# A change to a kernel

A Trainium2 kernel in Tile. Each change is traced through the code before it is run; then its result is given, and at the end why.

## The inputs

From the reference program:

~~~python
D_MODEL = 1024
BATCH = 1
SEQ = 512
DEPTH = 2
GRID_W = 64
HEAD_DIM = 64
NA_HEADS = D_MODEL // 128
NA_WIDTH = NA_HEADS * HEAD_DIM
NA_KH_MAX = 8
NA_KW = 16
GQA_HEADS = D_MODEL // 128
GQA_KV_HEADS = max(1, GQA_HEADS // 4)
GQA_WIDTH = GQA_HEADS * HEAD_DIM
GQA_KV_WIDTH = GQA_KV_HEADS * HEAD_DIM
Q_BLOCK = 128
ROPE_THETA = 10000.0
ROPE_AXIS_DIM = HEAD_DIM // 2
SG_WIDTH = D_MODEL // 2
SG_GROUPS = SG_WIDTH // HEAD_DIM
SG_CHUNK = 128
N_BRANCH = 3
LN_EPS = 1e-5
RMS_EPS = 1e-6
DEEPNORM_ALPHA = (2.0 * DEPTH) ** 0.25
DEEPNORM_BETA = (8.0 * DEPTH) ** -0.25
IN_SPLITS = (NA_WIDTH, NA_WIDTH, NA_WIDTH, NA_WIDTH,
             GQA_WIDTH, GQA_KV_WIDTH, GQA_KV_WIDTH, GQA_WIDTH,
             SG_WIDTH, SG_WIDTH, SG_WIDTH,
             N_BRANCH * D_MODEL)
IN_WIDTH = 4 * NA_WIDTH + 2 * GQA_WIDTH + 2 * GQA_KV_WIDTH + 3 * SG_WIDTH + N_BRANCH * D_MODEL
DEPTH_2 = 1
FOX_HEADS = 8
FOX_HEAD_DIM = 64
FOX_WIDTH = FOX_HEADS * FOX_HEAD_DIM
SSD_HEADS = 8
def setup_inputs(seed=0):
    out = dict(first_inputs(seed))
    for name, value in second_inputs(seed + 1).items():
        if name != "x":
            out[name + "_2"] = value
    return out
def setup_inputs(seed=0):
    import zlib
    import numpy as np
    out = dict(_drawn_inputs(seed))
    spreads = {}
    factors = {'b_in': 3.345,
     'na_rpb': 8.0,
     'q_norm_g': 8.0,
     'k_norm_g': 8.0,
     'sg_ln_g': 8.0,
     'sg_ln_b': 8.0,
     'sg_b': 8.0,
     'fox_f_bias_2': 2.712}
    for name, (base, spread) in spreads.items():
        noise = np.random.default_rng([zlib.crc32(name.encode()), seed]).standard_normal(out[name].shape)
        drawn = base * np.exp(spread * noise) if base else spread * noise
        out[name] = __import__('jax').numpy.asarray(drawn.astype(out[name].dtype))
    for name, factor in factors.items():
        out[name] = (out[name] * factor).astype(out[name].dtype)
    return out
~~~

## The kernel

This version passes the check below. Parts that the changes do not touch are left out, as marked.

~~~python
from collections import deque
from contextlib import ExitStack
import numpy as np
import concourse.bass as bass
import concourse.tile as tile
from concourse import mybir
F32 = mybir.dt.float32
F32R = mybir.dt.float32r
BF16 = mybir.dt.bfloat16
I32 = mybir.dt.int32
AF = mybir.ActivationFunctionType
ALU = mybir.AluOpType
AX = mybir.AxisListType
PSUM = bass.MemoryType.PSUM
DRAM = bass.MemoryType.DRAM
P = 128
S = 512
NEG = -1e30
LO = (0, 8, 24, 32)
class Net:
    def __init__(self, ctx, tc, a, out, dump=None, upto=99):
        self.tc, self.nc, self.a, self.out = tc, tc.nc, a, out
# ... lines 23 to 25 left out
        self.cp = ctx.enter_context(tc.tile_pool(name="const", bufs=1))
        self.sb = ctx.enter_context(tc.tile_pool(name="sb", bufs=1))
        self.wp = ctx.enter_context(tc.tile_pool(name="wp", bufs=4))
        self.sm = ctx.enter_context(tc.tile_pool(name="sm", bufs=6))
        self.ps = ctx.enter_context(tc.tile_pool(name="ps", bufs=1, space=PSUM))
        self.dr = ctx.enter_context(tc.tile_pool(name="dr", bufs=1, space=DRAM))
# ... lines 32 to 34 left out
    def nm(self, s):
        self.n += 1
        return f"{s}_{self.n}"
    def b2(self, dt=F32, shape=(P, 512)):
        return self.sb.tile(list(shape), dt, tag="b2", name=self.nm("b2"), bufs=NB2)
    def ld(self, shape=(P, 512)):
        return self.sb.tile(list(shape), F32, tag="ld", name=self.nm("ld"), bufs=NLD)
    def tmp(self, shape=(P, 512)):
        return self.sb.tile(list(shape), F32, tag="tmp", name=self.nm("tmp"), bufs=NTMP)
    def psum(self, tag, shape=(P, 512)):
        return self.ps.tile(list(shape), F32, tag=tag, name=self.nm("ps" + tag), bufs=PSB[tag])
    def small(self, w, dt=F32):
        return self.sm.tile([P, w], dt, tag=f"sm{w}", name=self.nm("sm"))
    def d(self, key, ap):
        if key in self.dump:
            self.nc.sync.dma_start(self.dump[key], ap)
    def load_w(self, src):
        nc, n = self.nc, src.shape[-1]
        hi = self.wp.tile([P, 1088], F32R, tag="whi", name=self.nm("wh"), bufs=NW)
        lo = self.wp.tile([P, 1088], F32R, tag="wlo", name=self.nm("wl"), bufs=NW)
        for o in range(0, min(n, 1024), 512):
            c = slice(o, n if o else min(n, 512))
            raw = self.wp.tile([P, 576], F32, tag="raw", name=self.nm("wr"), bufs=NR)[:, :c.stop - o]
            nc.sync.dma_start(raw, src[:, c])
            nc.scalar.copy(hi[:, c], raw)
            eng = nc.gpsimd if self.lo_gp[self.nlo % len(self.lo_gp)] else nc.vector
            eng.tensor_tensor(lo[:, c], raw, hi[:, c].bitcast(F32), op=ALU.subtract)
            self.nlo += 1
        return hi, lo
    def split(self, src, scale=None):
        nc = self.nc
        hi, lo = self.b2(F32R), self.b2(F32R)
        if scale is None:
            nc.scalar.copy(hi, src)
            nc.vector.tensor_tensor(lo, src, hi.bitcast(F32), op=ALU.subtract)
        else:
            nc.scalar.mul(hi, src, scale)
            nc.vector.scalar_tensor_tensor(lo, src, scale, hi.bitcast(F32), op0=ALU.mult, op1=ALU.subtract)
        return hi, lo
    def mm3(self, ps, ws, xs, first=True, last=True):
        n = len(ws)
        mm = self.nc.tensor.matmul
        for k, ((wh, wl), (xh, xl)) in enumerate(zip(ws, xs)):
            mm(ps, wh, xh, start=(first and k == 0), stop=False)
            mm(ps, wh, xl, start=False, stop=False)
            mm(ps, wl, xh, start=False, stop=(last and k == n - 1))
    def fm(self, src, w=None):
        hi, lo = w or self.load_w(src)
        ps = self.psum("mm")
        self.mm3(ps, [(hi[:, k * P:k * P + P], lo[:, k * P:k * P + P]) for k in range(8)],
                 [(self.xh[:, k], self.xl[:, k]) for k in range(8)])
        return ps
    def fm2(self, srcs):
        ws = [self.load_w(s) for s in srcs]
        pss = [self.psum("mm") for _ in srcs]
        for c in (slice(0, 256), slice(256, 512)):
            for (hi, lo), ps in zip(ws, pss):
                self.mm3(ps[:, c], [(hi[:, k * P:k * P + P], lo[:, k * P:k * P + P]) for k in range(8)],
                         [(self.xh[:, k, c], self.xl[:, k, c]) for k in range(8)])
        return pss
    def tm(self, srcs, use):
        for _ in self.jobs([self.tm_job(srcs, use)]):
            pass
    def jobs(self, js, ahead=2):
        held, i = deque(), 0
        for srcs, body in js:
            while i < len(js) and (not held or sum(len(js[k][0]) for k in range(i - len(held), i + 1)) <= ahead + 1):
                held.append([self.load_w(s) for s in js[i][0]])
                i += 1
            yield from body(held[0])
            held.popleft()
    def fm_job(self, src, use):
        def body(ws):
            hi, lo = ws[0]
            ps = self.psum("mm")
            xs = [(self.xh[:, k], self.xl[:, k]) for k in range(8)]
            ws = [(hi[:, k * P:k * P + P], lo[:, k * P:k * P + P]) for k in range(8)]
            for k in range(0, 8, 2):
                self.mm3(ps, ws[k:k + 2], xs[k:k + 2], k == 0, k == 6)
                if k == 6:
                    use(ps)
                yield
        return [src], body
    def tm_job(self, srcs, use):
        def body(un):
            m = 8 // len(srcs)
            n = srcs[0].shape[-1] // m
            ws = [(hi[:, k * n:k * n + n], lo[:, k * n:k * n + n]) for hi, lo in un for k in range(m)]
            for t in range(4):
                xs = [(self.xh[:, k, t * P:t * P + P], self.xl[:, k, t * P:t * P + P]) for k in range(8)]
                ps = self.psum("mm", (P, n))
                for k in range(0, 8, m):
                    self.mm3(ps, xs[k:k + m], ws[k:k + m], k == 0, k == 8 - m)
                    if k == 8 - m:
                        use(t, ps)
                    yield
        return srcs, body
    def fill(self, n=1, drain=False):
        while self.queue and (n > 0 or drain):
            try:
                next(self.queue[0])
                n -= 1
            except StopIteration:
                self.queue.popleft()
    def bc(self, off, n=512):
        t = self.ld()
        self.nc.sync.dma_start(t[:, :n], self.a["rows"][:, off:off + n].to_broadcast([P, n]))
        return t
    def row(self, name, n, part=0):
        return self.bc(self.a["roff"][name] + part, n)
    def col(self, name, i=0, n=1):
        o = self.a["coff"][name] + i
        return self.cols[:, o:o + n]
    def load_x(self, t):
        for i in range(2):
            self.nc.sync.dma_start(self.acc[2 * t + i], self.a["x"][t * P:t * P + P, i * 512:i * 512 + 512])
    def consts(self):
        nc, a, cp = self.nc, self.a, self.cp
        self.acc = [cp.tile([P, 512], F32, name=f"acc{i}") for i in range(8)]
        self.hd = self.dr.tile([S, 1024], F32, name="hd")
# ... lines 155 to 157 left out
        for _ in range(20):
            nc.tensor.matmul(self.psum("mm"), z[:, :P], z, start=True, stop=True)
        gb = [self.row("ln_in_" + n, 512, 512 * i) for i in range(2) for n in "gb"]
        self.ln_in = gb[::2], gb[1::2]
        self.ident = cp.tile([P, P], F32, name="ident")
        nc.sync.dma_start(self.ident, a["ident"])
        self.mhalf = cp.tile([P, 16], F32, name="mhalf")
        nc.vector.memset(self.mhalf, -0.5)
    def consts2(self):
        nc, a, cp = self.nc, self.a, self.cp
        nco = a["cols"].shape[1]
        self.cols = cp.tile([P, nco], F32, name="cols")
        nc.sync.dma_start(self.cols, a["cols"])
        self.hcols = cp.tile([P, nco], F32, name="hcols")
        nc.vector.tensor_scalar(self.hcols, self.cols, 0.5, None, op0=ALU.mult)
        self.ecols = cp.tile([P, 8], F32, name="ecols")
        for l in range(2):
            nc.vector.tensor_scalar(self.ecols[:, 4 * l:4 * l + 4], self.col(f"b{l}", 0, 4), 0.125, None, op0=ALU.mult)
        def bf(name, shape):
            st = self.ld(shape=(P, shape[1]))
            nc.sync.dma_start(st[:shape[0], :shape[1]], a[name])
            t = cp.tile(list(shape), BF16, name=name + "b")
            nc.vector.tensor_copy(t, st[:shape[0], :shape[1]])
            return t
        self.namask = cp.tile([P, 3, 32], F32, name="namask")
        nc.sync.dma_start(self.namask, a["namask"])
        self.causal = bf("causal", (P, P))
        self.causalT = bf("causalT", (P, 512))
        self.ones = cp.tile([P, 1], F32, name="ones")
        nc.vector.memset(self.ones, 1.0)
    def hcol(self, name, i=0, n=1):
        o = self.a["coff"][name] + i
        return self.hcols[:, o:o + n]
    def ln_tok(self, t, pre, g, b, alpha, add, keep, warm=0):
        nc = self.nc
        m = 4 if alpha is None else 2
        w = 1024 // m
        st = self.sm.tile([P, 4, 6], F32, tag="bnst", name=self.nm("bnst"))[:, :m]
        for i in range(m):
            nc.vector.bn_stats(st[:, i], pre[i * 2 // m][:, i * w % 512:i * w % 512 + w])
        mv = self.small(2)
        nc.vector.bn_aggr(mv, st)
        ve = self.small(1)
        nc.vector.tensor_scalar(ve, mv[:, 1:2], 1e-5, None, op0=ALU.add)
        rs = self.small(1)
        nc.gpsimd.tensor_tensor(rs, ve, self.mhalf[:, :1], op=ALU.pow)
        hs = []
        for i in range(2):
            h = self.b2()
            nc.vector.scalar_tensor_tensor(h, pre[i], mv[:, 0:1], g[i], op0=ALU.subtract, op1=ALU.mult)
            nc.vector.scalar_tensor_tensor(h, h, rs, b[i], op0=ALU.mult, op1=ALU.add)
            hs.append(h)
        if alpha is None:
            return hs
        for i in range(2):
# ... lines 213 to 218 left out
        for _ in range(warm):
            nc.tensor.matmul(self.psum("mm"), self.ident, hs[1], start=True, stop=True)
        for i in range(2):
            nc.scalar.mul(pre[i], hs[i], alpha)
            if add is not None:
                nc.gpsimd.tensor_tensor(pre[i], pre[i], add[i], op=ALU.add)
            if not keep:
                nc.sync.dma_start(self.hd[t * P:t * P + P, i * 512:i * 512 + 512], pre[i])
    def pre(self, t):
        return self.acc[2 * t:2 * t + 2]
    def load_h(self):
        for t in range(4):
            for i in range(2):
                self.nc.sync.dma_start(self.acc[2 * t + i], self.hd[t * P:t * P + P, i * 512:i * 512 + 512])
    def new_x(self):
        self.xh = self.sb.tile([P, 8, S], F32R, tag="xh", name=self.nm("xh"))
        self.xl = self.sb.tile([P, 8, S], F32R, tag="xl", name=self.nm("xl"))
    def rows2(self, name):
        return [self.row(name, 512, 512 * i) for i in range(2)]
    def softmax(self, src, mx, n, scale):
        nc = self.nc
        nm = self.small(1)
        nc.vector.tensor_scalar(nm, mx, -scale, None, op0=ALU.mult)
        e = self.b2()
        sm = self.small(1)
        nc.scalar.activation(e[:, :n], src, AF.Exp, bias=nm, scale=scale, accum_out=sm)
        r = self.small(1)
        nc.vector.reciprocal(r, sm)
        return e, r
    def weights_T(self, e, n):
        nc = self.nc
        pt = self.psum("t", (P, 4, P))
        for i in range(n):
            nc.tensor.transpose(pt[:, i], e[:, i * P:i * P + P], self.ident)
        pe = self.b2(shape=(P, 4, P))
        nc.scalar.copy(pe[:, :n], pt[:, :n])
        return pe
    def heads_q(self, src, scale=1.0):
        nc, out = self.nc, []
        for s in range(2):
            r, o = slice(64 * s, 64 * s + 64), slice(64 - 64 * s, 128 - 64 * s)
            q = self.b2(F32R)
            nc.scalar.mul(q[r], src[r], scale)
            nc.vector.scalar_tensor_tensor(q[o], src[r], scale, q[r].bitcast(F32), op0=ALU.mult, op1=ALU.subtract)
            out.append(q)
        return out
    def heads_k(self, src):
        nc, out = self.nc, []
        for s in range(2):
            r, o = slice(64 * s, 64 * s + 64), slice(64 - 64 * s, 128 - 64 * s)
            k, lo = self.b2(F32R), self.b2(F32R)
            nc.scalar.copy(k[r], src[r])
            nc.scalar.copy(k[o], src[r])
            nc.vector.tensor_tensor(lo[r], src[r], k[r].bitcast(F32), op=ALU.subtract)
            nc.scalar.copy(lo[o], lo[r].bitcast(F32))
            out.append((k, lo))
        return out
    def z_gate(self, bias_name, bi, out):
        nc = self.nc
        def use(ps):
            t = self.tmp()
            nc.scalar.activation(t, ps, AF.Tanh, bias=self.hcol(bias_name, bi), scale=0.5)
            nc.scalar.activation(out, ps, AF.Identity, bias=self.col(bias_name, bi))
            nc.vector.scalar_tensor_tensor(out, t, 1.0, out, op0=ALU.add, op1=ALU.mult)
        return use
    def gqa(self, l, zs):
# ... lines 285 to 302 left out
        add = self.rows2("b_out0") if l == 0 else None
        def kv(t, ps):
            nc.vector.tensor_tensor(k4[:, t], ps[:, :P], bk[:, :P], op=ALU.add)
            v, pv = vs[t // 2][:, t % 2], ps[:, P:256].rearrange("p (g d) -> p g d", g=2)
            nc.scalar.copy(v[:, ::3], pv)
            nc.vector.tensor_tensor(v[:, 1:3], pv, v[:, ::3].bitcast(F32), op=ALU.subtract)
        def qq(c):
            def use(t, ps):
                nc.vector.tensor_tensor(q4[t][:, c * 256:c * 256 + 256], ps, bq[:, c * 256:c * 256 + 256], op=ALU.add)
            return use
# ... lines 313 to 330 left out
        def norm_rope(u, tc_, ts_, split):
# ... lines 332 to 341 left out
            A, B = self.b2(shape=sh), self.b2(shape=sh)
# ... lines 343 to 345 left out
            if split == "k":
                A, B = (x.rearrange("p t g d -> p (t g) d") for x in (A, B))
# ... lines 348 to 363 left out
        def rot(t):
            return norm_rope(q4[t].rearrange("p (h d) -> p h d", d=64),
                             tabs[0][:, t, None].to_broadcast([P, 8, 64]), tabs[0][:, 4 + t, None].to_broadcast([P, 8, 64]), "q")
# ... lines 367 to 391 left out
        def weights(i):
            t, h = steps[i]
            ps = self.psum("s")
            q = qT[h // 4][:, (h % 4) * P:(h % 4) * P + P]
            g = h // 4
            nc.tensor.matmul(ps, q, kT[g][0], start=True, stop=False)
            nc.tensor.matmul(ps, q, kT[g][1], start=False, stop=True)
            mx = self.small(1)
            nc.vector.reduce_max(mx, ps, axis=AX.X)
            e, r = self.softmax(ps, mx, 512, 0.125)
            nc.gpsimd.tensor_scalar(e, e, r, None, op0=ALU.mult)
            return e
        def turn(i):
            pt = self.psum("t", (P, 2, 2, P))
            for k in range(2):
                for s in range(2):
                    o = (2 * (i % 2) + k) * P
                    nc.tensor.transpose(pt[:, k, s], es[i - i % 2 + s][:, o:o + P], self.ident)
            hi, lo = (self.b2(F32R, (P, 2, 2 * P)) for _ in range(2))
            pt = pt.rearrange("p k s q -> p k (s q)")
            nc.scalar.copy(hi, pt)
            nc.vector.tensor_tensor(lo, pt, hi.bitcast(F32), op=ALU.subtract)
            return hi, lo
        def values(i):
            g, (hi, lo), cols = steps[i][1] // 4, pes.pop(i), po[:, steps[i][1] // 4]
            for k in range(2):
                v, n = vs[i % 2][:, k, 2 * g:2 * g + 2].rearrange("p x d -> p (x d)"), 2 * (i % 2) + k
                nc.tensor.matmul(cols, v, hi[:, k], start=(n == 0), stop=False)
                nc.tensor.matmul(cols, v, lo[:, k], start=False, stop=(n == 3))
        def gate(t, i):
            y = self.b2(shape=(P, 2, P))
            for g in range(2):
                r, o = slice(64 * g, 64 * g + 64), slice(64 - 64 * g, 128 - 64 * g)
                yr = y[r].rearrange("p s q -> p (s q)")
                nc.scalar.copy(yr, po[o, g])
                nc.vector.scalar_tensor_tensor(yr, po[r, g], self.col(f"gvb{l}")[r], yr, op0=ALU.add, op1=ALU.add)
            for s in range(2):
                z = zs[i + s][:, t * P:t * P + P]
                nc.gpsimd.tensor_tensor(z, y[:, s], z, op=ALU.mult)
# ... lines 431 to 457 left out
        def sgv(t, ps):
            if not rows:
                rows.extend(self.row(f"sg{l}", 512, 512 * i) for i in range(3))
            vb, vg, vo = rows
            nc.vector.tensor_tensor(sv[t], ps, vb, op=ALU.add)
            st, mv, ve, rs = self.small(6), self.small(2), self.small(1), self.small(1)
            nc.vector.bn_stats(st, sv[t])
            nc.vector.bn_aggr(mv, st)
            nc.vector.tensor_scalar(ve, mv[:, 1:2], 1e-5, None, op0=ALU.add)
            nc.gpsimd.tensor_tensor(rs, ve, self.mhalf[:, :1], op=ALU.pow)
            nc.vector.scalar_tensor_tensor(sv[t], sv[t], mv[:, 0:1], vg, op0=ALU.subtract, op1=ALU.mult)
            nc.vector.scalar_tensor_tensor(sv[t], sv[t], rs, vo, op0=ALU.mult, op1=ALU.add)
        def nav(t, ps):
            v = self.tmp()
            nc.scalar.copy(v, ps)
            nc.sync.dma_start(vd[t * P:t * P + P], v)
        def ug(gp):
            def use(ps):
                nc.vector.scalar_tensor_tensor(uz[gp], ps, self.col(f"b{l}", 26 + gp), uz[gp], op0=ALU.add, op1=ALU.mult)
            return use
# ... lines 478 to 506 left out
    def na(self, l, vd):
# ... lines 508 to 510 left out
        def qj(hp):
            def use(ps):
                qf = self.tmp()
                nc.scalar.activation(qf.rearrange("p (j r c) -> p r j c", j=4, r=8), ps.rearrange("p (r j c) -> p r j c", j=4, r=8),
                                     AF.Identity, bias=self.ecols[:, 4 * l + hp:4 * l + hp + 1], scale=0.125)
                qs[hp] = self.heads_q(qf)
            return self.fm_job(fm[hp], use)
        def kj(hp):
            def use(ps):
                kf = self.tmp()
                nc.scalar.activation(kf.rearrange("p (c r) -> p r c", r=8), ps.rearrange("p (r c) -> p r c", r=8),
                                     AF.Identity, bias=self.col(f"b{l}", 4 + hp))
                kzs[hp] = self.heads_k(kf)
            return self.fm_job(fm[4 + hp], use)
        def zj(hp):
            def use(ps):
                ys[hp] = self.b2()
                self.z_gate(f"b{l}", 12 + hp, ys[hp])(ps)
            return self.fm_job(fm[8 + hp], use)
# ... lines 530 to 536 left out
        def load(hp):
# ... lines 538 to 545 left out
            for s in range(2):
                t = self.ld(shape=(P, 48, 8))
                nc.sync.dma_start(t, a[f"rpb{l}"][2 * hp + s])
                bts[hp].append(t)
        def bias(i):
            if i == len(steps):
                return
            hp, j = steps[i]
            if j == 2:
                bms[i] = bms[i - 1]
                return
            bms[i] = self.b2(shape=(P, 2, 32, 8))
            x0 = (16, 8, 8, 0)[j]
            for s in range(2):
                nc.gpsimd.tensor_tensor(bms[i][:, s], bts[hp][s][:, x0:x0 + 32],
                                        self.namask[:, (0, 1, 1, 2)[j], :, None].to_broadcast([P, 32, 8]), op=ALU.add)
# ... lines 562 to 616 left out
    def merge(self, *args, **kw):
        out = []
        for _ in self.merge_gen(out, *args, **kw):
            pass
        return out
# ... lines 622 to 626 left out
        def gj(dt):
            return self.gate_job(ts, dt, r, gates, bname, b0, self.tmp)
# ... lines 629 to 652 left out
    def gate_job(self, ts, dt, r, gates, bname, b0, buf):
        def use(ps):
            ts[dt] = buf()
            self.nc.scalar.activation(ts[dt], ps, AF.Tanh, bias=self.hcol(bname, b0 + 8 * r + dt), scale=0.5)
        return self.fm_job(gates(8 * r + dt), use)
    def proj_res_ln(self, groups, scale, g, b, alpha, add, keep=False, last=False, ln=True):
        nc = self.nc
        def put(t, ps, off, n):
            hv = self.pre(t)[off // 512][:, off % 512:off % 512 + n]
            nc.vector.scalar_tensor_tensor(hv, ps, scale, hv, op0=ALU.mult, op1=ALU.add)
        def unit(s, n):
            hi, lo = self.load_w(s)
            return [(hi[:, k * n:k * n + n], lo[:, k * n:k * n + n]) for k in range(s.shape[-1] // n)]
        def part(t, xs):
            return [(h[:, t * P:t * P + P], l[:, t * P:t * P + P]) for h, l in xs]
# ... lines 668 to 692 left out
    def layer1(self, l):
        nc, a = self.nc, self.a
        fm, wbr = a[f"w1fm{l}"], a[f"wbr{l}"]
        def merge(f, *args, **k):
            return f(*args, wbr, lambda i: fm[24 + i], f"b{l}", 38, **k)
        def step():
            if l or ready:
                next(self.prep, None)
        vd = self.dr.tile([S, 512], F32, name=f"vd{l}")
# ... lines 702 to 719 left out
        alpha, add = (2.0 ** 0.5, self.rows2("b_out1")) if l == 0 else (2.0 ** 0.25, None)
# ... lines 721 to 726 left out
    def fdt(self, fd):
        nc, a = self.nc, self.a
        ps = self.psum("t")
        R = slice(0, 40)
# ... lines 731 to 743 left out
        D, CS, DT = self.b2(), self.b2(), self.b2()
        nc.vector.memset(D, 0.0)
        F, T = slice(0, 8), slice(32, 40)
# ... lines 747 to 755 left out
        self.csd = self.dr.tile([40, 512], F32, name="csd")
# ... lines 757 to 762 left out
        cc = self.sb.tile([P, 4, 48], F32, tag="cc", name="cc")
        nc.vector.tensor_copy(cc, pc)
        self.cc = cc
        yield
    def bcast_row(self, out, r):
        self.nc.sync.dma_start(out, self.csd[r:r + 1].to_broadcast([out.shape[0], 512]))
    def fox(self, xb, zz, step):
# ... lines 770 to 772 left out
        fd = self.b2(shape=(P, 4, 5, 8))
        nc.gpsimd.memset(fd, 0.0)
        def vv(c):
            def use(t, ps):
                nc.scalar.copy(v[t][:, c * 256:c * 256 + 256], ps[:, :256])
                if c:
                    nc.vector.tensor_copy(fd[:, t, ::4], ps[:, 256:].rearrange("p (g h) -> p g h", g=2))
            return use
        def qj(hp):
            def use(ps):
                q[hp] = self.heads_q(ps, 0.125)
            return self.fm_job(fm[hp], use)
        def kj(hp):
            def use(ps):
                kz[hp] = self.heads_k(ps)
            return self.fm_job(fm[4 + hp], use)
        def xj(i):
            def use(ps):
                z = self.conv(ps, lambda k: self.hcol("cw", 5 * i + k), 4, self.hcol("cw", 5 * i + 4))
                t = self.tmp()
                nc.scalar.activation(t, z, AF.Tanh)
                nc.vector.scalar_tensor_tensor(z, t, 1.0, z, op0=ALU.add, op1=ALU.mult)
                xb[i] = z
            return self.fm_job(fm[12 + i], use)
        js = [self.tm_job([a[f"w2tm{c}"][0, 0], a[f"w2tm{c}"][0, 1]], vv(c)) for c in (1, 0)] + [qj(0), kj(0)]
        def zj(i):
            def use(ps):
                z = zz[i] = self.b2()
                t = self.tmp()
                nc.scalar.activation(t, ps, AF.Tanh, scale=0.5)
                nc.vector.scalar_tensor_tensor(z, t, 1.0, ps, op0=ALU.add, op1=ALU.mult)
            return self.fm_job(fm[8 + i], use)
        def uj(F):
            return self.fm_job(fm[18 + F], lambda ps: self.s5_in(F, ps))
# ... lines 807 to 818 left out
        def sums(hp):
            cks[hp] = []
            for s in range(2):
                c, m = self.b2(), self.b2()
                self.bcast_row(c, 2 * hp + s)
                nc.gpsimd.tensor_tensor(m.rearrange("p (t q) -> p t q", t=4), c.rearrange("p (t q) -> p t q", t=4),
                                        self.causal[:, None].to_broadcast([P, 4, P]), op=ALU.subtract)
                cks[hp].append((c, m))
        sums(0)
        self.fill(4)
        def weights(hp, t):
# ... lines 830 to 833 left out
            for s in range(2):
                qt, (kh, kl) = q[hp][s][:, t * P:t * P + P], kz[hp][s]
                nc.tensor.matmul(pss[s][:, :nn], qt, kh[:, :nn], start=True, stop=False)
                nc.tensor.matmul(pss[s][:, :nn], qt, kl[:, :nn], start=False, stop=True)
            mx, nm, sm, r = (self.small(2) for _ in range(4))
            for s in range(2):
                c, m = cks[hp][s]
                nc.vector.tensor_tensor_reduce(out=es[s][:, :n], in0=pss[s][:, :n], in1=m[:, :n], op0=ALU.subtract, op1=ALU.max,
                                               scale=1.0, scalar=-3e38, accum_out=mx[:, s:s + 1])
                if t < 3:
                    nc.gpsimd.tensor_copy(m[:, n - P:n], c[:, n - P:n])
            cq = self.cc[:, t, 2 * hp:2 * hp + 2]
            nc.vector.scalar_tensor_tensor(nm, mx, -1.0, cq, op0=ALU.mult, op1=ALU.subtract)
            nc.vector.tensor_tensor(nm, nm, cq, op=ALU.add)
            for s in range(2):
                nc.scalar.activation(es[s][:, :n], es[s][:, :n], AF.Exp, bias=nm[:, s:s + 1], accum_out=sm[:, s:s + 1])
            nc.vector.reciprocal(r, sm)
            for s in range(2):
                nc.vector.tensor_scalar(es[s][:, :n], es[s][:, :n], r[:, s:s + 1], None, op0=ALU.mult)
# ... lines 853 to 883 left out
                                                 start=(k == 0), stop=(k == t + i - 1))
                    nc.scalar.copy(ys[hp][:, t * P - P:t * P + P], po.rearrange("p i q -> p (i q)"))
                if t == 3:
                    self.d(f"fox_{hp}", ys[hp])
            self.fill(1)
            step(1)
        while xb[5] is None:
            self.fill(1)
        return ys
    def conv(self, ps, col, k, bias):
        nc = self.nc
        acc = self.b2()
        nc.scalar.activation(acc, ps, AF.Identity, bias=bias, scale=col(k - 1))
        for d in range(1, k):
            nc.vector.scalar_tensor_tensor(acc[:, d:], ps[:, :S - d], col(k - 1 - d), acc[:, d:], op0=ALU.mult, op1=ALU.add)
        return acc
    def ssd(self, xb, zz, step):
        nc, a = self.nc, self.a
        fm = a["w2fm"]
        xs, bm, cm = xb[:4], xb[4], xb[5]
        pl = self.psum("s", (P, 4, 8))
        nc.tensor.matmul(pl, self.ident[:, 127:128].to_broadcast([P, P]), self.cc[:, :, 32:40], start=True, stop=True)
        tot = self.sm.tile([P, 4, 8], F32, tag="tot", name="tot", bufs=1)
        nc.scalar.activation(tot, pl, AF.Exp)
        de = self.sm.tile([P, 4, 8], F32, tag="de", name="de", bufs=1)
        nc.vector.tensor_tensor(de, pl, self.cc[:, :, 32:40], op=ALU.subtract)
        nc.scalar.activation(de, de, AF.Exp)
        ncs = self.sm.tile([P, 4, 8], F32, tag="ncs", name="ncs", bufs=1)
        nc.vector.tensor_scalar(ncs, self.cc[:, :, 32:40], -1.0, None, op0=ALU.mult)
        pt = self.psum("t")
        for c in range(4):
            nc.tensor.transpose(pt[:, c * P:c * P + P], bm[:, c * P:c * P + P], self.ident)
        bt = self.b2()
        nc.scalar.copy(bt, pt)
        xdt, st, xes = [], [], []
        def state(c):
            xe, pst = xes[c], self.psum("s", (P, 4, 64))
            for g in range(2):
                nc.tensor.matmul(pst[64 * g:64 * g + 64], bt[:, c * P + 64 * g:c * P + 64 * g + 64], xe[:, 4 * g:4 * g + 4],
                                 start=True, stop=True)
            z = self.sb.tile([P, 4, 64], F32, tag="st", name=self.nm("st"), bufs=3)
            if c == 0:
                nc.vector.tensor_copy(z, pst)
            else:
                for g in range(2):
                    r = slice(64 * g, 64 * g + 64)
                    nc.vector.tensor_tensor(z[r], st[-1][r], tot[r, c, 4 * g:4 * g + 4, None].to_broadcast([64, 4, 64]), op=ALU.mult)
                nc.vector.tensor_tensor(z, z, pst, op=ALU.add)
            st.append(z)
        for c in range(4):
            pt = self.psum("t")
            for f in range(4):
                nc.tensor.transpose(pt[:, f * P:f * P + P], xs[f][:, c * P:c * P + P], self.ident)
            xd = self.b2(shape=(P, 8, 64))
            nc.vector.tensor_tensor(xd, pt.rearrange("p (h d) -> p h d", d=64), self.cc[:, c, 40:48, None].to_broadcast([P, 8, 64]), op=ALU.mult)
            xdt.append(xd)
            self.fill(1)
            step(1)
            if c < 3:
                xes.append(self.b2(shape=(P, 8, 64)))
                nc.gpsimd.tensor_tensor(xes[c], xd, de[:, c, :, None].to_broadcast([P, 8, 64]), op=ALU.mult)
            if c:
                state(c - 1)
                self.fill(1)
        def sums(j):
            out = [self.b2() for _ in range(3)]
            for s in range(2):
                self.bcast_row(out[s], 32 + 2 * j + s)
                nc.gpsimd.tensor_tensor(out[s], out[s], self.causalT, op=ALU.add)
                self.bcast_row(out[2][64 * s:64 * s + 64], 32 + 2 * j + s)
            return out
        nxt = sums(0)
        cmz = []
        for g in range(2):
            z = self.b2()
            nc.gpsimd.memset(z[64 - 64 * g:128 - 64 * g], 0.0)
            nc.vector.tensor_copy(z[64 * g:64 * g + 64], cm[64 * g:64 * g + 64])
            cmz.append(z)
        ms, mts, cbs = [], {}, {}
        def decay(j):
            nonlocal nxt
            g = j // 2
            if j % 2 == 0:
                cbs[g] = self.psum("s")
                for c in range(4):
                    nc.tensor.matmul(cbs[g][:, c * P:c * P + P], bm[:, c * P:c * P + P], cmz[g][:, c * P:c * P + P], start=True, stop=True)
            *pbs, e = nxt
            nxt = sums(j + 1) if j < 3 else None
            for s in range(2):
                h = 2 * j + s
                m = pbs[s]
                for c in range(4):
                    nc.scalar.activation(m[:, c * P:c * P + P], m[:, c * P:c * P + P], AF.Exp, bias=ncs[:, c, h:h + 1])
                nc.vector.tensor_tensor(m, m, cbs[g], op=ALU.mult)
                self.fill(1)
                step(1)
            nc.scalar.activation(e, e, AF.Exp)
            mts[j] = pbs, e
        decay(0)
        for j in range(4):
            if j < 3:
                decay(j + 1)
            g, (mt, e) = j // 2, mts.pop(j)
            pd = self.psum("t")
            for c in range(4):
                for s in range(2):
                    h = 2 * j + s
                    nc.tensor.matmul(pd[64 * s:64 * s + 64, c * P:c * P + P], xdt[c][:, h], mt[s][:, c * P:c * P + P], start=True, stop=True)
            po = self.psum("t")
            for c in range(1, 4):
                for s in range(2):
                    hh = (2 * j + s) % 4
                    nc.tensor.matmul(po[64 * s:64 * s + 64, c * P:c * P + P], st[c - 1][:, hh], cmz[g][:, c * P:c * P + P],
                                     start=True, stop=True)
            y = self.b2()
            nc.vector.scalar_tensor_tensor(y, xs[j], self.col("dskip", j), pd, op0=ALU.mult, op1=ALU.add)
            self.fill(1)
            step(1)
            nc.vector.tensor_tensor(e[:, P:], po[:, P:], e[:, P:], op=ALU.mult)
            nc.vector.tensor_tensor(y[:, P:], y[:, P:], e[:, P:], op=ALU.add)
            while zz[j] is None:
# ... lines 1005 to 1008 left out
        for g in range(2):
# ... lines 1010 to 1016 left out
            for t in range(4):
                nc.tensor.matmul(pr[:, t:t + 1], sq[0][:, t * P:t * P + P], self.ones[:, :1], start=True, stop=True)
            r = self.small(4)
            nc.vector.tensor_scalar(r, pr, 1.0 / 256, 4e-5, op0=ALU.mult, op1=ALU.add)
            r2 = self.small(4)
            nc.gpsimd.tensor_tensor(r2, r, self.mhalf[:, :4], op=ALU.pow)
            self.fill(3)
            pb = self.psum("t")
            for t in range(4):
                nc.tensor.matmul(pb[:, t * P:t * P + P], r2[:, t:t + 1].to_broadcast([P, P]), self.ident, start=True, stop=True)
            for j in range(2):
                y = ms[2 * g + j]
# ... lines 1029 to 1032 left out
    def s5_params(self):
        nc, a = self.nc, self.a
        W = 272
# ... lines 1036 to 1039 left out
        def new():
            return self.b2()[:, :W]
        v = nc.vector
        lre = new()
        v.tensor_scalar(lre, ar, -1e-4, None, op0=ALU.min)
        def exp(x, out):
            n, r, q = new(), new(), new()
            ov = new()
            v.tensor_scalar(ov, x, 89.0, None, op0=ALU.is_ge)
            v.tensor_scalar(r, x, -104.0, 88.7, op0=ALU.max, op1=ALU.min)
            v.tensor_scalar(n, r, 1.4426950408889634, MAGIC, op0=ALU.mult, op1=ALU.add)
            v.tensor_scalar(n, n, -MAGIC, None, op0=ALU.add)
# ... lines 1052 to 1060 left out
            n1, n2 = (self.b2(I32)[:, :W] for _ in range(2))
            v.tensor_scalar(r, n, -64.0, 64.0, op0=ALU.max, op1=ALU.min)
            v.tensor_tensor(n, n, r, op=ALU.subtract)
            v.tensor_scalar(n1, r, 127.0, 8388608.0, op0=ALU.add, op1=ALU.mult)
# ... lines 1065 to 1067 left out
            v.tensor_tensor(q, q, n2.bitcast(F32), op=ALU.mult)
            v.tensor_scalar(ov, ov, 3.0e38, None, op0=ALU.mult)
            v.scalar_tensor_tensor(out, ov, 3.0e38, q, op0=ALU.mult, op1=ALU.add)
        step = new()
        yield from exp(ls, step)
# ... lines 1073 to 1082 left out
        for c in (6.28125, 0.00193500518798828125, 3.0199159819567529e-07):
            v.scalar_tensor_tensor(arg, n, -c, arg, op0=ALU.mult, op1=ALU.add)
        v.tensor_scalar(arg, arg, PI, -PI, op0=ALU.min, op1=ALU.max)
        sn, cs = new(), new()
        yield
        nc.scalar.activation(cs, arg, AF.Sin, scale=0.5)
        nc.scalar.activation(sn, arg, AF.Sin)
        v.tensor_tensor(cs, cs, cs, op=ALU.mult)
        v.tensor_scalar(cs, cs, -2.0, 1.0, op0=ALU.mult, op1=ALU.add)
        self.magb = self.cp.tile([P, 16], F32, name="magb")
# ... lines 1093 to 1096 left out
        for k in range(9):
# ... lines 1098 to 1101 left out
            n1, n3 = (self.sm.tile([P, 16], F32, tag="cw", name=self.nm("cw"), bufs=16) for _ in range(2))
            n2 = self.sm.tile([P, 16], F32, tag="cn", name=self.nm("cn"), bufs=2)
# ... lines 1104 to 1132 left out
        self.tabd = self.dr.tile([4, 2, P, 512], F32, name="tabd")
# ... lines 1134 to 1151 left out
        def cmul(eng, o, x, y, neg=False):
            u1, u2 = (self.tmp(shape=(P, 16, 16)) for _ in range(2))
            eng.tensor_tensor(u1, x[0], y[0], op=ALU.mult)
            eng.tensor_tensor(u2, x[1], y[1], op=ALU.mult)
            eng.tensor_tensor(o[0], u1, u2, op=(ALU.subtract, ALU.add)[neg])
            u1, u2 = (self.tmp(shape=(P, 16, 16)) for _ in range(2))
            eng.tensor_tensor(u1, x[0], y[1], op=ALU.mult)
            eng.tensor_tensor(u2, x[1], y[0], op=ALU.mult)
            eng.tensor_tensor(o[1], u1, u2, op=(ALU.add, ALU.subtract)[neg])
# ... lines 1161 to 1167 left out
        self.lbd = self.dr.tile([4, 4, P, 256], F32, name="lbd")
# ... lines 1169 to 1198 left out
        self.cbd = self.dr.tile([4, 2, P, 512], F32, name="cbd")
        self.dbd = self.dr.tile([4, 4, P, P], F32, name="dbd")
# ... lines 1201 to 1203 left out
        def spread(out, src, F):
            g.tensor_tensor(out, src[:, 4 * F:4 * F + 4, None].to_broadcast([P, 4, 2, 16]), par.to_broadcast([P, 4, 2, 16]), op=ALU.mult)
# ... lines 1206 to 1234 left out
        self.usd = self.dr.tile([4, P, 512], F32, name="usd")
        self.ysd = self.dr.tile([4, P, 512], F32, name="ysd")
    def s5_in(self, F, pu):
        nc = self.nc
        u = self.b2()
        nc.scalar.copy(u.rearrange("p (j b) -> p b j", j=BT), pu.rearrange("p (b j) -> p b j", j=BT))
        nc.sync.dma_start(self.usd[F], u)
        ub = self.b2(shape=(P, 4, P))
        src = self.usd[F].rearrange("(i r) (j b) -> j r i b", r=32, j=BT)
        for j in range(BT):
            nc.sync.dma_start(ub[32 * j:32 * j + 32], src[j])
        self.ub[F] = ub
    def s5(self, gys, tags):
# ... lines 1248 to 1251 left out
        def load(F):
            w = [self.b2(shape=(P, 2, 256)) for _ in range(2)]
            for h in range(2):
                nc.sync.dma_start(w[h], self.lbd[F, 2 * h:2 * h + 2].rearrange("i p n -> p i n"))
            tb = [self.ld(B4) for _ in range(2)]
            for i in range(2):
                nc.sync.dma_start(tb[i].rearrange("p i t -> p (i t)"), self.tabd[F, i])
            return w, tb
        def load2(F):
            ce = [self.ld(B4) for _ in range(2)]
            for i in range(2):
                nc.sync.dma_start(ce[i].rearrange("p i t -> p (i t)"), self.cbd[F, i])
            db = self.ld(B4)
            nc.sync.dma_start(db, self.dbd[F].rearrange("i p n -> p i n"))
            return ce, db
        def close(F):
            yn = backs.pop(F)
            nat = yn.rearrange("p (j b) -> p b j", j=BT)
            hi, lo = self.b2(F32R), self.b2(F32R)
            h3, l3 = (x.rearrange("p (b j) -> p b j", j=BT) for x in (hi, lo))
            nc.scalar.mul(h3, nat, 0.5)
            v.scalar_tensor_tensor(l3, nat, 0.5, h3.bitcast(F32), op0=ALU.mult, op1=ALU.subtract)
            gys.append((hi, lo))
        w, tb = load(0)
        yield
        for F in range(4):
# ... lines 1278 to 1316 left out
            for i in range(4):
                q = slice(i * P, i * P + P)
                nc.tensor.matmul(py[:, q], db[:, i], ub[:, i], start=True, stop=False)
                for k, z in enumerate((zr, zi)):
                    nc.tensor.matmul(py[:, i * P + 1:i * P + P], ce[k][:, i], z[:, i, 0:P - 1], start=False, stop=(k == 1))
# ... lines 1322 to 1326 left out
            yield
            nc.scalar.activation(t, t, AF.Tanh, scale=0.7978845608028654)
            v.scalar_tensor_tensor(y, t, 1.0, y, op0=ALU.add, op1=ALU.mult)
            dst = self.ysd[F].rearrange("(i r) (j b) -> j r i b", r=32, j=BT)
# ... lines 1331 to 1339 left out
    def glu(self, gys):
# ... lines 1341 to 1343 left out
        for dp in range(2):
            hi, lo = self.load_w(a["wglu"][dp])
            for dd in range(2):
# ... lines 1347 to 1349 left out
                t, t2 = self.tmp(), self.b2()
                nc.scalar.activation(t, pp, AF.Tanh, bias=self.hcol("bglu", f), scale=0.5)
                v.scalar_tensor_tensor(t2, t, 1.0, gys[f][1].bitcast(F32), op0=ALU.add, op1=ALU.mult)
                v.scalar_tensor_tensor(t, t, 1.0, gys[f][0].bitcast(F32), op0=ALU.add, op1=ALU.mult)
# ... lines 1354 to 1357 left out
    def block2(self):
# ... lines 1359 to 1363 left out
        def step(n):
            due[0] += n
            while due[0] >= 1:
                due[0] -= 1
                next(s5, None)
        def merge(r, ys, n=0.0, **k):
            out = []
            for _ in self.merge_gen(out, r, ys, a["wbr2"], lambda i: a["w2fm"][22 + i], "bg", 0, **k):
                step(n)
            return out
# ... lines 1374 to 1376 left out
        yb = self.ssd(xb, zz, lambda n: step(RS))
        self.fill(drain=True)
        tags[:] = "s", "t"
        merge(0, ya, RM, first=True, ts=ts)
        merge(1, yb, RM)
        for _ in s5:
            pass
        self.lo_gp = (0,)
        m = merge(2, self.glu(gys), last=True)
        self.load_h()
        g, b = self.rows2("ln1_g"), self.rows2("ln1_b")
        self.new_x()
        wo = a["wout2"]
        self.proj_res_ln([(m, 512, 512 * c, [wo[c, u] for u in range(4)]) for c in range(2)],
                         0.5, g, b, 2.0 ** 0.25, None, keep=True)
        if "h2" in self.dump:
            for i in range(2):
# ... lines 1394 to 1396 left out
        for half in range(2):
# ... lines 1398 to 1408 left out
            def cut(w):
                return [w[:, k:min(k + 1024, w.shape[1])] for k in range(0, w.shape[1], 1024)]
            groups = [(acts, 512, 512 * c, cut(a["wdown"][2 * half + c])) for c in range(2 - half)]
            if half:
                groups += [(acts, 256, 512 + 256 * c, cut(a["wdown1"][c])) for c in range(2)]
                g, b = self.rows2("ln2_g"), self.rows2("ln2_b")
                self.proj_res_ln(groups, 1.0, g, b, None, None, last=True)
            else:
                self.proj_res_ln(groups, 1.0, None, None, None, None, ln=False)
NB2 = 43
NLD = 7
NTMP = 3
NW = 4
NR = 6
PSB = {"mm": 3, "s": 2, "t": 2, "v": 1}
RF = 0.5
RS = 0.5
RM = 0.5
BT = 4
MAGIC = 12582912.0
PI = 3.1415925
def build(tc, a, out, dump=None, upto=99):
    with ExitStack() as ctx:
        n = Net(ctx, tc, a, out, dump, upto)
        n.consts()
        for l in range(2):
            if upto > l:
                n.layer1(l)
        if upto > 2:
            n.block2()
def _fm(w):
    k, f = w.shape
    return np.ascontiguousarray(w.reshape(k // P, P, f // P, P).transpose(2, 1, 0, 3)).reshape(f // P, P, k)
def _pair(w):
    k, f = w.shape
    return np.ascontiguousarray(w.reshape(k // P, P, f // 256, 256).transpose(2, 1, 0, 3)).reshape(f // 256, P, k * 2)
def _tm(w, n=256):
    k, f = w.shape
    return np.ascontiguousarray(w.reshape(2, k // 256, P, f // n, n).transpose(3, 0, 2, 1, 4)).reshape(f // n, 2, P, k * n // 256)
def _wide(w):
    f = w.shape[1] // 512
    return np.ascontiguousarray(w.reshape(4, 2, P, f, 512).transpose(3, 0, 2, 1, 4)).reshape(f, 4, P, 1024)
def _constants():
    c = {"ident": np.eye(P, dtype=np.float32)}
    t = np.arange(S)
    freqs = np.float32(10000.0) ** (-np.arange(0, 32, 2, dtype=np.float32) / np.float32(32))
    ang = np.concatenate([(t // 64).astype(np.float32)[:, None] * freqs, (t % 64).astype(np.float32)[:, None] * freqs], -1)
    cs, sn = np.cos(ang).astype(np.float32), np.sin(ang).astype(np.float32)
    c["rope"] = np.ascontiguousarray(np.concatenate([np.stack([cs, cs], -1).reshape(S, 64), np.stack([sn, -sn], -1).reshape(S, 64)]))
    m = np.zeros((P, 3, 32), np.float32)
    for i, j in enumerate((0, 1, 3)):
        for cc in range(16):
            q = 16 * j + cc
            st = min(max(q - 8, 0), 48)
            k = LO[j] + np.arange(32)
            m[cc::16, i, (k < st) | (k >= st + 16)] = NEG
    c["namask"] = m
    q = np.arange(P)
    c["causal"] = np.where(q[None, :] > q[:, None], np.float32(NEG), np.float32(0)).astype(np.float32)
    c["causalT"] = np.ascontiguousarray(np.tile(c["causal"].T, (1, 4)))
    r = np.ones((P, S), np.float32)
    r[32:40, ::P] = 0
    c["rst"] = r
    return c
def _rpb_index():
    r, cc = np.arange(P) // 16, np.arange(P) % 16
    kr, x = np.arange(8), np.arange(48)
    ro = kr[None, None, :] - r[:, None, None] + 7
    co = np.clip(x[None, :, None] - 16 - cc[:, None, None] + 15, 0, 30)
    return (ro * 31 + co).reshape(-1)
def prepare(i):
    i = {k: np.asarray(v) for k, v in i.items()}
    a = dict(_constants())
    cols, coff, rows, roff = [], {}, [], {}
    def addc(name, arr):
        coff[name] = sum(x.shape[1] for x in cols)
        cols.append(arr)
    def addr(name, arr):
        roff[name] = sum(x.size for x in rows)
        rows.append(arr.reshape(-1))
    a["x"] = np.ascontiguousarray(i["x"].reshape(S, 1024))
    addr("ln_in_g", i["ln_in_g"])
    addr("ln_in_b", i["ln_in_b"])
    idx = _rpb_index()
    pairs = np.arange(512).reshape(2, 4, 64).transpose(1, 0, 2).reshape(-1)
    for l in range(2):
        w, b = i["w_in"][l], i["b_in"][l]
# ... lines 1496 to 1507 left out
        addr(f"lnp_b{l}", i["ln_post_b"][l])
        a[f"sgw{l}"] = np.ascontiguousarray(i["sg_w"][l].transpose(2, 0, 1))
        a[f"sgb{l}"] = np.ascontiguousarray(i["sg_b"][l].reshape(4, 2, P).transpose(1, 0, 2))
        a[f"rpb{l}"] = np.ascontiguousarray(i["na_rpb"][l].reshape(8, 15 * 31)[:, idx]).reshape(8, P, 48, 8)
        a[f"wbr{l}"] = np.stack([_pair(x) for x in (i["w_br_a"][l], i["w_br_b"][l][pairs], i["w_br_c"][l])])
        a[f"wout{l}"] = _wide(i["w_out"][l])
# ... lines 1514 to 1517 left out
    def at(pairs):
        c = np.zeros((P, 1), np.float32)
        for p, v in pairs:
            c[p:p + v.size, 0] = v.reshape(-1)
        return c
# ... lines 1523 to 1532 left out
    addc("fw", fw.reshape(4, 44, P).transpose(2, 1, 0).reshape(P, 176))
    addc("par2", (np.arange(P)[:, None] // 64 == np.arange(2)[None]).astype(np.float32))
    addc("eye32", (np.arange(P)[:, None] % 32 == np.arange(32)[None]).astype(np.float32))
    addc("par", (np.arange(P)[:, None] // 16 % 2 == np.arange(2)[None]).astype(np.float32))
    def s5p(v):
        r1 = np.repeat(v.reshape(4, 8, 1, 64), 16, axis=2).transpose(1, 2, 0, 3).reshape(P, 256)
        return np.concatenate([r1, v.reshape(16, P).T], 1)
# ... lines 1540 to 1548 left out
    wd = i["ffn_w_down_2"][0].reshape(2, 11, P, 2, 512)
    a["wdown"] = np.ascontiguousarray(wd.transpose(0, 3, 2, 1, 4)).reshape(4, P, 5632)[:3]
    wd = wd[1, :, :, 1].reshape(11, P, 2, 256)
    a["wdown1"] = np.ascontiguousarray(wd.transpose(2, 1, 0, 3)).reshape(2, P, 2816)
    for n in ("ln1_g", "ln1_b", "ln2_g", "ln2_b"):
        addr(n, i[n + "_2"])
    a["cols"] = np.ascontiguousarray(np.concatenate(cols, 1))
    a["rows"] = np.concatenate(rows)[None]
    return a, coff, roff
def kernel(**inputs):
    import concourse.bacc as bacc
    from concourse.bass_utils import run_bass_kernel_spmd
    arrays, coff, roff = prepare(inputs)
    nc = bacc.Bacc("TRN2", target_bir_lowering=False, num_devices=1, dynamic_dma_scratch_size=1024)
    a = {k: nc.dram_tensor("in_" + k, v.shape, F32, kind="ExternalInput").ap() for k, v in arrays.items()}
    a["coff"], a["roff"] = coff, roff
    out = nc.dram_tensor("out", (S, 1024), F32, kind="ExternalOutput").ap()
    with tile.TileContext(nc) as tc:
        build(tc, a, out)
    r = run_bass_kernel_spmd(nc, [{"in_" + k: v for k, v in arrays.items()}], core_ids=[0])
    return r.results[0]["out"].reshape(1, S, 1024)
~~~

## The check

Each version is built for the chip and then run in the instruction-level simulator with its race detector on. The run must end, and the outputs must be finite and agree with the reference within bounds. A version can fail by a data race, a semaphore race, a deadlock, NaN or inf, wrong values, a read of memory that it has not written, or a refusal by the build. The simulator fills memory that was never written with NaN and refuses most reads of bytes that still belong to an earlier tile. Tile gives a tile its slot at its first write; tiles of one tag take their slots in the order in which the code first writes them, while other ready work may be reordered; a deadlock over slots is found when the kernel is built.

## Change 1, to the kernel above

~~~diff
--- before.py
+++ after.py
@@ -182,7 +182,7 @@
         self.namask = cp.tile([P, 3, 32], F32, name="namask")
         nc.sync.dma_start(self.namask, a["namask"])
         self.causal = bf("causal", (P, P))
-        self.causalT = bf("causalT", (P, 512))
+        self.keepT = bf("keepT", (P, 512))
         self.ones = cp.tile([P, 1], F32, name="ones")
         nc.vector.memset(self.ones, 1.0)
     def hcol(self, name, i=0, n=1):
@@ -949,7 +949,6 @@
             out = [self.b2() for _ in range(3)]
             for s in range(2):
                 self.bcast_row(out[s], 32 + 2 * j + s)
-                nc.gpsimd.tensor_tensor(out[s], out[s], self.causalT, op=ALU.add)
                 self.bcast_row(out[2][64 * s:64 * s + 64], 32 + 2 * j + s)
             return out
         nxt = sums(0)
@@ -964,9 +963,11 @@
             nonlocal nxt
             g = j // 2
             if j % 2 == 0:
-                cbs[g] = self.psum("s")
+                cb = self.psum("s")
                 for c in range(4):
-                    nc.tensor.matmul(cbs[g][:, c * P:c * P + P], bm[:, c * P:c * P + P], cmz[g][:, c * P:c * P + P], start=True, stop=True)
+                    nc.tensor.matmul(cb[:, c * P:c * P + P], bm[:, c * P:c * P + P], cmz[g][:, c * P:c * P + P], start=True, stop=True)
+                cbs[g] = self.b2()
+                nc.vector.tensor_tensor(cbs[g], cb, self.keepT, op=ALU.mult)
             *pbs, e = nxt
             nxt = sums(j + 1) if j < 3 else None
             for s in range(2):
@@ -974,7 +975,7 @@
                 m = pbs[s]
                 for c in range(4):
                     nc.scalar.activation(m[:, c * P:c * P + P], m[:, c * P:c * P + P], AF.Exp, bias=ncs[:, c, h:h + 1])
-                nc.vector.tensor_tensor(m, m, cbs[g], op=ALU.mult)
+                nc.vector.scalar_tensor_tensor(m, m, 3.0e38, cbs[g], op0=ALU.min, op1=ALU.mult)
                 self.fill(1)
                 step(1)
             nc.scalar.activation(e, e, AF.Exp)
@@ -1465,7 +1466,7 @@
     c["namask"] = m
     q = np.arange(P)
     c["causal"] = np.where(q[None, :] > q[:, None], np.float32(NEG), np.float32(0)).astype(np.float32)
-    c["causalT"] = np.ascontiguousarray(np.tile(c["causal"].T, (1, 4)))
+    c["keepT"] = np.ascontiguousarray(np.tile((c["causal"].T == 0).astype(np.float32), (1, 4)))
     r = np.ones((P, S), np.float32)
     r[32:40, ::P] = 0
     c["rst"] = r
~~~

### Trace

1. The hunks, in order.
 - `consts2`: the constant tile `causalT` (bf16, [128,512]) becomes `keepT`, same shape and dtype, loaded by `bf`.
 - `sums` in `ssd`: the GpSimd add of the mask into `out[s]` goes away.
 - `decay`, first part: `cb` is the PSUM tile of tag "s"; `cbs[g]` becomes a new "b2" tile, written by a VectorE multiply of `cb` by `keepT`.
 - `decay`, second part: `m` times `cbs[g]` becomes `min(m, 3.0e38) * cbs[g]`.
 - `_constants`: `causalT` becomes `keepT`, holding 1 and 0.

2. Who writes `keepT`? `_constants` puts key "keepT" in `c`, and `prepare` starts with `a = dict(_constants())`. `kernel` declares a DRAM tensor for every key of `arrays`. `bf("keepT", (P, 512))` loads `a["keepT"]` into an `ld` tile by DMA and copies it to bf16 in full. The values 0 and 1 are exact in bf16. The tile takes the same 1024 bytes per partition as before. Every printed use of `causalT` is changed; whether an omitted line names it cannot be told.

3. Is the mask the right way round? `causal[p, f]` is NEG for f > p. Its transpose is NEG for p > f, so `keepT[p, f]` is 1 for f >= p. In `decay` the score is `bm[:, c].T @ cmz[g][:, c]`, so partitions are the key position and the free axis is the query position. Query >= key is kept. For p=0 all 128 columns are kept; for p=64, columns 64 to 127; for p=127, column 127 alone. `np.tile(..., (1, 4))` repeats this for the four chunks, as the four matmuls fill 128-column slices. The kept set equals the old one.

4. Are the values the same after the move? Before, masked entries were cs - 1e30, so Exp gave 0. Now masked entries hold exp(cs[q] - cs[k]) with q < k. Kept entries: the exponent is the same as before and the product is `exp * cb * 1`. Masked entries: `cb * 0` is 0 or -0 when `cb` is finite, and `min(m, 3.0e38) * 0` is 0. So the matmul into `pd` sees the same matrix.

5. Can the masked exponent overflow? The sums restart at each 128 columns (`r[32:40, ::P] = 0`), and cs falls along a chunk if the decay is negative, so cs[q] - cs[k] is positive in the masked triangle. Beyond about 88.7 Exp gives +inf. The `min` against 3.0e38 turns that into a finite number before the multiply, so inf times 0 never forms. The Trainium skill states for the ScalarE tables that special values have per-function results (exp: +Inf to +Inf). The lines computing cs are omitted in `fdt`, so the size cannot be formed. What stays open is whether an inf in the intermediate `m` would itself be counted against the version; no stored result after the `min` carries it.

6. Are the new operands legal? `tensor_tensor(cbs[g], cb, self.keepT)` reads one PSUM input and one SBUF input on VectorE. The Trainium skill's PSUM page allows at most one tensor input from PSUM per VectorE instruction, and there is one. The output is fp32 in SBUF. The `scalar_tensor_tensor` has an immediate 3.0e38, which fits fp32, and two SBUF inputs starting at partition 0, hence in one quadrant; the in-place output covers exactly its input, element for element. This instruction formerly read `cbs[g]` in PSUM; now no PSUM access remains there.

7. Is the ordering whole with the GpSimd add gone? `out[s]` is now written by the `bcast_row` DMA and next read by the `nc.scalar.activation` in `decay`. Both go through the same tile, so the dependency from DMA to ScalarE is tracked; the removed instruction took only its own waits with it. `bcast_row(out[2][...])` writes two disjoint 64-partition halves of another tile, unchanged. `e` was never masked.

8. Does PSUM tag "s" (2 slots) get worse? Previously `cbs[0]` held a bank from `decay(0)` until the last multiply of `decay(1)`, and `cbs[1]` from `decay(2)` to `decay(3)`. Now `cb` is released after one VectorE read just behind its four matmuls. Other "s" users meet a shorter hold, so this tag only loosens.

9. Does "b2" (43 slots) run out? In `decay(1)`: four `xs`, `bm`, up to four `zz`, four `xdt`, two `cmz`, three tiles in `mts[0]`, three of `nxt`, three of the new `sums(2)`: 24 at most. `cbs[0]`, live from `decay(0)` to the end of `decay(1)`, makes 25. In `decay(2)`: `cbs[0]` is dead and `cbs[1]` takes one, so never two of them at once. `decay(3)` calls no `sums`, which takes off three. To 25 must be added the `ub` and work tiles of `s5`, and gate tiles of the queue, whose buffers are chosen in omitted lines of `fill_jobs`. That total cannot be formed; 18 slots stand for it.

10. Can the order of first writes block on the one extra slot? `cbs[0]` is first written after `cmz` and before `sums(1)`; it needs `cb`, `keepT` and a free slot. Earlier `xes` tiles end at `state(0..2)`, `bt` ends with the last `state`, and `cm` ends with the `cmz` copies, all earlier in code. So at `decay(0)` five tiles (three `xes`, `bt`, `cm`) have just come free against nine wanted (three `nxt`, two `cmz`, three of `sums(1)`, `cbs[0]`). On the printed lines nothing later is needed to free the slot; the queue's holdings are the unknown.

11. Weighing. Mask direction, values, names, operand legality and PSUM hold close on the printed lines. Two risks remain, both resting on unseen lines: inf in the masked triangle between Exp and `min`, and one more "b2" tile at a time in `ssd`, which could make a slot cycle. The riskiest new access is the read of an overflowed `m`, closed for the output by `op0=ALU.min` ahead of the multiply. The forecast is a pass, with moderate confidence.

Verdict before the run: it passes the check (chance of passing: 60 in 100).

### Result

The version produced NaN or inf.

~~~text
NonfiniteError: dt.float32@b2_3126_13976_set:[[512, 128], [1, 128]]_acted has 387 nonfinite elements, 2.362060546875%
~~~

## Trying a fix

Step 5 left this fault open: the check counts inf in the Exp's own output. One 128-column activation in `decay` writes 128 x 128 = 16384 elements, and 387 are 2.362 percent. The cap must precede Exp; `min(cs[q], cs[k])` leaves kept exponents alone.

~~~diff
--- before.py
+++ after.py
@@ -974,7 +974,9 @@
                 h = 2 * j + s
                 m = pbs[s]
+                m3 = m.rearrange("p (c q) -> p c q", c=4)
+                nc.vector.tensor_tensor(m3, m3, self.cc[:, :, 32 + h:33 + h].to_broadcast([P, 4, P]), op=ALU.min)
                 for c in range(4):
                     nc.scalar.activation(m[:, c * P:c * P + P], m[:, c * P:c * P + P], AF.Exp, bias=ncs[:, c, h:h + 1])
-                nc.vector.scalar_tensor_tensor(m, m, 3.0e38, cbs[g], op0=ALU.min, op1=ALU.mult)
+                nc.vector.tensor_tensor(m, m, cbs[g], op=ALU.mult)
                 self.fill(1)
                 step(1)
~~~

After the new `min` every exponent is at most 0, so Exp stays at most 1 and `keepT` still zeroes the masked part. Kept values stay equal if cs never rises within a chunk, likely since `de` relies on the same decay. No tile is added. The remaining risks are that unseen cs arithmetic, the broadcast operand, and the extra "b2" tile of the change, whose slot total cannot be formed. Chance of passing: 87 in 100.

The patched version passed the check.

The run confirms that no Exp result here is nonfinite any more and that values stay within bounds; it was not run on a chip. The patch cures the fault and keeps `keepT`. It gives up the change's clamp after Exp and puts a VectorE `min` ahead of each head's four Exps. "leaves kept exponents alone" is stated flatly, but needs cs never to rise within a chunk, which rests on left-out lines of `fdt`; the forecast said likely.

## Why change 1 failed

The check fails a version for NaN or inf, and the message shows that it applies this to an activation's result, not only to the kernel's outputs. Before the change, the added -1e30 made Exp give 0 on masked entries. Without it, cs[q] - cs[k] with q < k reaches Exp as it is, and where it is large enough the fp32 result is inf. On a chip (not run) the change's own `min` would bound an inf before `keepT`'s zero multiplies, so the stored product would likely be right: an objection of the checker only.

The trace in hindsight. Step 5 found the spot and left open whether an inf in `m` counts. Its closing words, "no stored result after the `min` carries it", are true but do not settle that question: the activation itself stores `m` in SBUF before the `min`. The `3.0e38` clamp showed that the change allowed for a large masked exponent.

The same step also leaned on the rule of the Trainium skill's page "ScalarE: Activation LUTs" for a +Inf input; here the input is finite and large, which by its activation tables page goes to the high saturation cubic.

Step 11 weighed the inf as one of two risks and forecast a pass. Step 9 names a `fill_jobs` that no printed line defines or calls; it serves only `layer1`, so the gate tiles queued during `ssd` do not come from it. The second risk, a "b2" cycle, did not occur, and the patched version, which passed, keeps that extra tile.

To carry over. When a mask moves from before an exponential to after it, evaluate the exponential over the masked elements too: a clamp in the following instruction comes after the inf is stored and checked.
